# A change to a kernel

A Trainium2 kernel in Tile for eight cores. Each change is traced through the code before it is run; then its result is given, and at the end why.

## The inputs

From the reference program:

~~~python
D_MODEL = 1024
BATCH = 1
SEQ = 2048
DEPTH = 1
SSM_WIDTH = 512
SSM_GROUP = 16
SSM_GROUPS = SSM_WIDTH // SSM_GROUP
SSM_STATE = 64
ATT_HEADS = 8
ATT_HEAD_DIM = 64
ATT_WIDTH = ATT_HEADS * ATT_HEAD_DIM
KV_LATENT = 128
IDX_HEADS = 4
IDX_HEAD_DIM = 64
TOPK_MAX = 256
Q_BLOCK = 128
FFN_HIDDEN = ((-(-8 * D_MODEL // 3) + 255) // 256) * 256
IN_SIZES = (SSM_WIDTH, ATT_WIDTH, KV_LATENT, IDX_HEADS * IDX_HEAD_DIM, IDX_HEAD_DIM, IDX_HEADS, D_MODEL, D_MODEL)
D_IN = sum(IN_SIZES)
EPS = 1e-6
kernel_name = "hybrid_s5_dsa_swiglu_adaln"
~~~

## The kernel

This version passes the check below. Parts that the changes do not touch are left out, as marked.

~~~python
import math
import numpy as np
import concourse.bass as bass
from concourse import mybir
from concourse.replica_groups import PhysicalAddress, get_dma_mask_from_physical, logical_to_physical_core_id
F32 = mybir.dt.float32
BF16 = mybir.dt.bfloat16
F16 = mybir.dt.float16
ACT = mybir.ActivationFunctionType
OP = mybir.AluOpType
AX = mybir.AxisListType
CORES = ("core_a", "core_b", "hbm")
GROUPS = [list(range(8))]
EPS = 1e-6
NEG = -1.0e30
MAGIC = 12582912.0
TWO_PI = 2.0 * math.pi
D, HID, TOPK = 1024, 2816, 256
C_XS, C_Q, C_IX, C_GA = 0, 512, 1024, 1476
N_IX = 452
SPAN = 2.0 ** 13
ACC = 2.0 ** -14
DELTA = SPAN * 2.0 ** -31
QS = 256.0
NEG_S = -3.0 * SPAN
RLB = 5
NIT = 16
NST = 8
NITA = 15
RING = 6
NPRE = 4
NO_A = (2, 3, 9, 13)
def input_shard_spec():
    return {
        "w_mod": (None, None, CORES),
        "b_mod": (None, CORES),
    }
def kernel(tc, ins, outs):
    nc = tc.nc
    out = outs[0]
    vec, act, pool, pe, sp = nc.vector, nc.scalar, nc.gpsimd, nc.tensor, nc.sync
    import contextlib
    st = contextlib.ExitStack()
    with st:
        cst = st.enter_context(tc.sbuf_pool(name="cst", bufs=1))
        sml = st.enter_context(tc.sbuf_pool(name="sml", bufs=2))
        wk = st.enter_context(tc.sbuf_pool(name="wk", bufs=2))
        big = st.enter_context(tc.sbuf_pool(name="big", bufs=1))
        ring = st.enter_context(tc.sbuf_pool(name="ring", bufs=1))
        phase = contextlib.ExitStack()
        st.enter_context(phase)
        def newpool(name):
            phase.close()
            return phase.enter_context(tc.sbuf_pool(name=name, bufs=1, reuse_waits="tile"))
        er = newpool("er")
        ps = st.enter_context(tc.psum_pool(name="ps", bufs=4))
        pl = st.enter_context(tc.psum_pool(name="pl", bufs=2))
        def T(shape, dt, name, p=cst, **kw):
            return p.tile(list(shape), dt, name=name, **kw)
        def mmps(name="mm"):
            return ps.tile([128, 512], F32, name=name, tag="mm")
        def allgather(dst, src, stream=None):
            with tc.collective(replica_groups=GROUPS, shared_outs=[dst], sems=1, stream=stream) as cc:
                (r,) = cc.sems
                n = len(src.shape) - 1
                f = " ".join("abcd"[:n])
                inc = cc.remote_dma_broadcast_einops(dst, src, remote_sem=r, repeat=f"R p {f} -> S p R {f}")
                cc.wait_inc(r, inc, acquire=[dst])
        def alltoall(dst, src, stream=None):
            with tc.collective(replica_groups=GROUPS, shared_outs=[dst], sems=1, stream=stream) as cc:
                (r,) = cc.sems
                inc = cc.remote_dma_broadcast_einops(
                    dst, src, remote_sem=r, rearrange="R (S c) f -> S (R c) f", sizes={"S": 8, "R": 8})
                cc.wait_inc(r, inc, acquire=[dst])
        ET = mybir.EngineType
        start = contextlib.ExitStack()
        start.enter_context(tc.manual_schedule(engines={ET.PE, ET.Activation, ET.DVE, ET.Pool, ET.SP}))
        crw = T([8, 128], BF16, "crw")
        sp.dma_start(crw[:], ins["c"][0].rearrange("(k p) -> k p", p=128))
        pid = sp.partition_id()
        lvals = nc.inline_tensor(np.repeat(np.arange(8, dtype=np.float32)[:, None], 128, 1).reshape(8, 128, 1))
        lval = T([128, 1], F32, "lval")
        sp.dma_start(lval[:], lvals[bass.ds(pid, 1)].rearrange("o p f -> (o p) f"))
        wmod = T([128, 8, 768], BF16, "wmod", er, tag="w0")
        wmv = ins["w_mod"][0].rearrange("(k p) n -> p k n", p=128)
        sp.dma_start(wmod[:, 0:4], wmv[:, 0:4])
        act.dma_start(wmod[:, 4:8], wmv[:, 4:8])
        x_sb = T([128, 2, D], BF16, "x_sb", big)
        xv = ins["x"][0].rearrange("(t j l) d -> l j t d", l=8, j=128)
        sp.dma_start(x_sb[:], xv[bass.ds(pid, 1)].rearrange("o j t d -> (o j) t d"))
        def wview(name, c0=None, c1=None):
            v = ins[name][0]
            if c0 is not None:
                v = v[:, c0:c1]
            return v.rearrange("(k p) n -> p k n", p=128)
        wix = T([128, 8, N_IX], BF16, "wix", er)
# ... lines 97 to 100 left out
        mhalf = T([128, 8], F32, "mhalf")
# ... lines 102 to 111 left out
        def bcast(ap_1d, n, name):
            t = T([128, n], BF16, name)
            pool.dma_start(t[:], ap_1d.unsqueeze(0).broadcast_to([128, n]))
            return t
        gc = bcast(ins["kv_norm_g"][0], 128, "gc")
        gk = bcast(ins["idx_k_norm_g"][0], 64, "gk")
        def pt_(name, shape=(128, 4), p=cst):
            return T(list(shape), F32, name, p)
        def ptt(o, a, b, op):
            pool.tensor_tensor(out=o, in0=a, in1=b, op=op)
        def pts(o, a, s1, s2, o1, o2=None):
            if o2 is None:
                pool.tensor_scalar(o, a, s1, None, op0=o1)
            else:
                pool.tensor_scalar(o, a, s1, s2, op0=o1, op1=o2)
        pool.memset(wix[:, 0, 0:1], 0.0)
        sp.dma_start(wix[:], wview("w_in", C_IX, C_IX + N_IX))
        def mine(name, pat):
            v = ins[name][0].rearrange("(g s) " + pat + " -> s g " + pat, s=8)
            return v[bass.ds(pid, 1)].rearrange("o g " + pat + " -> (o g) " + pat)
# ... lines 132 to 150 left out
        idb = T([128, 128], BF16, "idb")
# ... lines 152 to 158 left out
        def rsqrt_pool(dst, src, w):
            pool.tensor_tensor(out=dst, in0=src, in1=mhalf[:, 0:w], op=OP.pow)
        tp = ps.tile([128, 512], BF16, name="tp", tag="mm")
# ... lines 162 to 180 left out
        for kh in range(2):
            pm = pl.tile([128, 1024], F32, name="pm", tag="pb")
# ... lines 183 to 187 left out
        tp2 = ps.tile([128, 512], BF16, name="tp2", tag="mm")
# ... lines 189 to 192 left out
        pvec = T([128, 46], F32, "pvec")
# ... lines 194 to 226 left out
        act.activation(dtv[:], ldt[:], ACT.Exp)
        def wtile(name, shape, view, after=None, eng=vec):
            t = T(shape, BF16, name, ring, tag="w", bufs=RING)
            if after is not None:
                eng.tensor_copy(t[:, 0, 0:1], after)
            sp.dma_start(t[:], view)
            return t
# ... lines 234 to 238 left out
        m24 = T([128, 24], BF16, "m24")
# ... lines 240 to 247 left out
        pts_ = [pl.tile([128, 1024], F32, name="pix", tag="pb") for _ in range(2)]
        trs = {}
        def xtrans(t):
            for k in range(8):
                if t == 0 and k % 2 == 0:
                    tx = mmps("tx")
                    trs[k], trs[k + 1] = tx[:, 0:256], tx[:, 256:512]
                pe.transpose(trs[k][:, 128 * t:128 * t + 128], xn[:, t, 128 * k:128 * k + 128], idf[:])
        def proj(k):
            for t in range(2):
                for i, u in enumerate((uh, ul)):
                    pe.matmul(pts_[t][:, 0:N_IX], lhsT=u[:, k, 128 * t:128 * t + 128], rhs=wix[:, k, :],
                              start=(k == 0 and i == 0), stop=(k == 7 and i == 1))
# ... lines 261 to 266 left out
        NP = 9
# ... lines 268 to 277 left out
        are, aim = svec[:, 0:4], svec[:, 4:8]
# ... lines 279 to 292 left out
        def outer(o, v, w):
            ptt(o, v.unsqueeze(1).broadcast_to([128, 4, NP]), w.unsqueeze(2).broadcast_to([128, 4, NP]), OP.mult)
# ... lines 295 to 334 left out
        def xs_proj(gp, g2):
            if g2 == 0:
                pxs.append(mmps("px"))
            g = 2 * gp + g2
            for k in range(8):
                pe.matmul(pxs[gp][:, 256 * g2:256 * g2 + 256], lhsT=wxs[:, k, 128 * g:128 * g + 128], rhs=uh[:, k, :], start=(k == 0), stop=(k == 7))
        def xs_copy(gp):
            act.copy(xst[:, 2 * gp:2 * gp + 2, :].rearrange("p a b -> p (a b)"), pxs[gp][:])
# ... lines 343 to 355 left out
        def q_squares(t):
            for h in range(4):
                act.activation(jq[:, 0:64], pts_[t][:, 128 + 64 * h:192 + 64 * h], ACT.Square, accum_out=s8[:, t, h:h + 1])
        q_squares(0)
        def inv_norm(t):
            vec.tensor_scalar(s8[:, t], s8[:, t], 1e-30, None, op0=OP.add)
            rsqrt_pool(r8[:, t], s8[:, t], 4)
        kth = ps.tile([128, 1024], F16, name="kth", tag="mm")
# ... lines 364 to 377 left out
        KT = T([128, 8, 256], F16, "KT", big, tag="KT")
# ... lines 379 to 386 left out
        def q_ops(t):
# ... lines 388 to 392 left out
            def tr(src, dst):
                th = ps.tile([128, 512], F16, name="thq", tag="mm")
                for h in range(4):
                    pe.transpose(th[:, 128 * h:128 * h + 128], src[:, h].rearrange("p a b -> p (a b)"), idh[:])
                return lambda: act.copy(dst[:, :, 128 * t:128 * t + 128], th[:].rearrange("p (h q) -> p h q", h=4))
# ... lines 398 to 403 left out
        wrow = T([128, 2, 4], F32, "wrow")
        wa = T([128, 2, 4], F32, "wa", sml)
        wsum = T([128, 2], F32, "wsum", sml)
        wn = T([128, 2, 4], F32, "wn", sml)
        lo = T([128, 2], F32, "lo", sml)
        qa[0]()
        qa[1]()
# ... lines 411 to 421 left out
        for t in range(2):
            act.activation(cnf[:, t], pts_[t][:, 0:128], ACT.Copy, scale=rc_[:, t:t + 1])
        pool.tensor_tensor(out=kvs[:, 256:512].rearrange("p (t c) -> p t c", t=2), in0=cnf[:], in1=gc[:].unsqueeze(1).broadcast_to([128, 2, 128]), op=OP.mult)
        vec.tensor_reduce(out=wsum[:], in_=wa[:], axis=AX.X, op=OP.add, apply_absolute_value=True)
        vec.tensor_scalar(wsum[:], wsum[:], gkm[:, 0:1], 8.5, op0=OP.mult, op1=OP.mult)
        vec.tensor_scalar(wsum[:], wsum[:], 1e-30, None, op0=OP.add)
        vec.reciprocal(wsum[:], wsum[:])
        for t in range(2):
            vec.tensor_scalar(wrow[:, t, :], wa[:, t, :], wsum[:, t:t + 1], SPAN * ACC / QS, op0=OP.mult, op1=OP.mult)
        wgv, wuv_ = wview("w_ffn_gate"), wview("w_ffn_up")
        wdv = ins["w_ffn_down"][0].rearrange("(k p) n -> p k n", p=128)
        ptab = nc.inline_tensor(np.repeat((2.0 ** -np.arange(NIT + 1, dtype=np.float32))[None], 128, 0))
        pw2 = T([128, NIT + 1], F32, "pw2")
        sp.dma_start(pw2[:], ptab[:, :])
        idx9 = T([128, 9], F32, "idx9")
        pool.iota(idx9[:], pattern=[[2, 9]], base=0, channel_multiplier=0, allow_small_or_imprecise_dtypes=True)
# ... lines 438 to 440 left out
        md = newpool("md")
        tiles = ((accA, 128, 1024), (accB, 256, 2048))
        steps = [0]
        def score(t, h, r0, on_pool=False):
            acc, n, tot = tiles[t]
            rs_ = 512 // n
            steps[0] += 1
            pi = mmps("pi")[:] if steps[0] % 2 else pl.tile([128, 1024], F32, name="pi", tag="pb")[:, 0:512]
            kr = KT[:, r0:r0 + rs_, 0:n]
            pe.matmul(pi, lhsT=qhT[:, h, 128 * t:128 * t + 128], rhs=kr, start=True, stop=False)
            pe.matmul(pi, lhsT=qlT[:, h, 128 * t:128 * t + 128], rhs=kr, start=False, stop=True)
            av = acc[:, r0:r0 + rs_, :].rearrange("p r j -> p (r j)")
            if on_pool:
                rl = T([128, 4, 256], F32, "rlp", md, tag=("lnr", "Ep")[h % 2])[:, 0:2].rearrange("p a b -> p (a b)")
                act.activation(rl, pi, ACT.Relu)
                pool.tensor_scalar(rl, rl, wrow[:, t, h:h + 1], None, op0=OP.mult)
                pool.tensor_tensor(out=av, in0=av, in1=rl, op=OP.add)
            else:
                rl = T([128, 512], F32, "rl", md, tag="rl", bufs=RLB)
                act.activation(rl[:], pi, ACT.Relu)
                vec.scalar_tensor_tensor(out=av, in0=rl[:], scalar=wrow[:, t, h:h + 1], in1=av, op0=OP.mult, op1=OP.add)
        todo = [(0, h, r0) for h in range(4) for r0 in (0, 4)] + [(1, h, 4) for h in range(4)]
        todo += [(1, h, r0) for h in range(4) for r0 in (0, 2)]
        def score_n(n):
            for _ in range(n):
                score(*todo.pop(0))
        crt = pt_("crt", (128, 2, 4, 16), p=md)
        crn = pt_("crn", (128, 2, 4, 16), p=md)
        def ctab(i):
            tcp = ps.tile([128, 512], BF16, name="tcp", tag="mm")
            pe.transpose(tcp[:, 0:64], crow[:, i].rearrange("p a b -> p (a b)"), idb[0:64, 0:64])
            act.copy(crt[:, i].rearrange("p g c -> p (g c)"), tcp[:, 0:64])
            act.mul(crn[:, i].rearrange("p g c -> p (g c)"), tcp[:, 0:64], -1.0)
        score_n(3)
        cth = ps.tile([128, 1024], F16, name="cth", tag="mm")
        for t in range(2):
            pe.transpose(cth[:, 128 * t:128 * t + 128], kvs[:, 256 + 128 * t:384 + 128 * t], idh[:])
        act.copy(kvs[:, 0:256], cth[:, 0:256])
        kv = T([128, 8, 512], F16, "kv", big)
        allgather(kv[:], kvs[:])
        cT = kv[:, :, 0:256]
        cN = kv[:, :, 256:512].rearrange("p r (t c) -> p r t c", t=2)
        wg = [wtile(f"wg{i}", [128, 8, 512], wview("w_in", C_GA + 512 * i, C_GA + 512 * (i + 1)), kvs[:, 0:1]) for i in range(4)]
        lng = T([128, 2, 4, 256], F32, "lng", md)
        nio = pt_("nio", (128, 256), p=md)
# ... lines 486 to 488 left out
        for hf in range(2):
            ptt(trg[:, 2 * hf:2 * hf + 2], trg[:, 2 * hf:2 * hf + 2], mg[:, hf].unsqueeze(1).broadcast_to([128, 2, 4, NP]), OP.mult)
        ptt(lb[:], lb[:], mg[:, 1, :, 1].unsqueeze(1).broadcast_to([128, 2, 4]), OP.mult)
        m8 = pt_("m8", p=md)
        pool.tensor_copy(m8[:], mg[:, 1, :, 8])
# ... lines 494 to 505 left out
        score_n(1)
        qb_copies = [qb[3](), qb[4]()]
        score_n(1)
        qb_copies[0]()
        score_n(2)
        qb_copies[1]()
        score_n(1)
        for h in range(4):
            todo.insert(2 * h + 1, (1, h, 6))
        score_n(4)
        xs_copy(1)
        score_n(4)
        ctab(0)
        score_n(3)
        ctab(1)
        score_n(5)
        accs = [a[:].rearrange("p r j -> p (r j)") for a in (accA, accB)]
        cst_t = lng
        jkA = T([128, 1024], BF16, "jkA", md, tag="rl", bufs=RLB)
        def tiny(name, w=1):
            return T([128, w], F32, name, sml, tag=name, bufs=2)
        def countA(neg_thr, c, jk=jkA):
            act.activation(jk[:], accs[0], ACT.Sign, scale=1.0 / ACC, bias=neg_thr, accum_out=c)
        cs2 = T([128, 2, 2], F32, "cs2", sml)
        for e in range(2):
            countA(nedge[:, e:e + 1], cs2[:, e, 0:1])
        act.activation(lng[:, 0], lng[:, 1], ACT.Identity, bias=actc[:, 0:1])
        lnrs = {}
        for hf in (0, 1):
            lnrs[hf] = T([128, 4, 256], F32, f"lnr{hf}", md, tag=("lnr", "Ep")[hf])
            act.activation(lnrs[hf][:], lng[:, hf], ACT.Identity, bias=actc[:, 1:2])
            act.activation(lnrs[hf][:], lnrs[hf][:], ACT.Identity, bias=actc[:, 2:3])
        lm1 = pt_("lm1", p=md)
        pts(lm1[:], lb[:, 0], -1.0, None, OP.add)
# ... lines 540 to 549 left out
        def bc16(a):
            return a.unsqueeze(2).broadcast_to([128, 4, 16])
        bbr = pt_("bbr", (128, 4, 16), p=md)
        bbi = pt_("bbi", (128, 4, 16), p=md)
# ... lines 554 to 560 left out
        WET = T([128, 4, 8, 16], BF16, "WET", md)
        WSWT = T([128, 4, 8, 16], BF16, "WSWT", md)
        WY = T([128, 4, 9, 16], BF16, "WY", md)
        WY2 = T([128, 4, 9, 16], BF16, "WY2", md)
        def pair(dst, n, terms, op):
            os_ = []
            for q, (kd, coef) in enumerate(terms):
                o = T([128, 4, 9, 16], F32, f"pr{q}", md, tag=f"pr{q}")
                ptt(o[:, :, 0:n, :], coef.unsqueeze(2).broadcast_to([128, 4, n, 16]),
                    trg[:, kd, :, 0:n].unsqueeze(3).broadcast_to([128, 4, n, 16]), OP.mult)
                os_.append(o[:, :, 0:n, :])
            ptt(dst[:], os_[0], os_[1], op)
        pair(WET, 8, ((0, bbr[:]), (1, bbi[:])), OP.subtract)
        X = T([128, 4, 256], BF16, "X", big, tag="X")
        alltoall(X[:].rearrange("p g j -> p (g j)"), xst[:].rearrange("p g j -> p (g j)"))
        pair(WSWT, 8, ((1, bbr[:]), (0, bbi[:])), OP.add)
        for hf in (0, 1):
            ptt(lng[:, hf], lng[:, hf], lnrs[hf][:], OP.subtract)
        pair(WY, 9, ((2, crt[:, 0]), (3, crt[:, 1])), OP.subtract)
        def f_cst():
            act.activation(cst_t[:], lng[:], ACT.Sin, scale=TWO_PI)
        CTt, STt = cst_t[:, 0], cst_t[:, 1]
        wide = T([128, 2048], F32, "wide", md)
        w16 = wide[:].bitcast(F16)
        y16, j16 = w16[:, 0:2048], w16[:, 2048:4096]
        def countB(thr, c):
            vec.tensor_scalar(j16, y16, thr, None, op0=OP.is_ge, op1=OP.add, accum_out=c)
        wukT = T([128, 4, 128], BF16, "wukT", md)
        qT = T([128, 4, 256], F16, "qT", md, tag="zc")
        qlat = T([128, 8, 256], F16, "qlat", big)
        qlv = qlat[:].rearrange("p (a b) j -> p a b j", b=2)
        def f_wuk():
            tw = ps.tile([128, 512], BF16, name="tw", tag="mm")
            for hp in range(4):
                pe.transpose(tw[:, 128 * hp:128 * hp + 128], wuk[:, 128 * hp:128 * hp + 128], idb[:])
            act.copy(wukT[:].rearrange("p a b -> p (a b)"), tw[:])
        pqs = {}
        def f_q(gp):
            pq = mmps("pq")
            for g2 in range(2):
                hp = 2 * gp + g2
                for k in range(8):
                    pe.matmul(pq[:, 256 * g2:256 * g2 + 256], lhsT=wq[:, k, 128 * hp:128 * hp + 128], rhs=uh[:, k, :],
                              start=(k == 0), stop=(k == 7))
            pqs[gp] = pq
        def f_qc(gp):
            act.copy(qT[:, 2 * gp:2 * gp + 2, :].rearrange("p a b -> p (a b)"), pqs[gp][:])
        def f_ql(h2, hh):
            pa = mmps("pqa")
            for i in range(2):
                hp = 2 * hh + i
                pe.matmul(pa[:, 256 * i:256 * i + 256], lhsT=wukT[64 * h2:64 * h2 + 64, hp, :],
                          rhs=qT[64 * h2:64 * h2 + 64, hp, :], start=True, stop=True)
            act.mul(qlv[:, 2 * hh:2 * hh + 2, h2, :], pa[:].rearrange("p (a j) -> p a j", a=2), 0.125)
        sga = T([128, 8, 256], BF16, "sga", big, tag="qhl")
        sgb = T([128, 8, 256], BF16, "sgb", big)
        pgs = {}
        def f_gmm(i):
            pgs[i] = pg = pl.tile([128, 1024], F32, name="pg", tag="pb")
            for f in range(4):
                for k in range(8):
                    pe.matmul(pg[:, 256 * f:256 * f + 256], lhsT=wg[i][:, k, 128 * f:128 * f + 128], rhs=uh[:, k, :],
                              start=(k == 0), stop=(k == 7))
        def f_gev(i):
            dst = (sga, sgb)[i // 2]
            act.activation(dst[:, 4 * (i % 2):4 * (i % 2) + 4, :].rearrange("p a b -> p (a b)"), pgs[i][:], ACT.Sigmoid)
        gbc = T([128, 3, D], BF16, "gbc", big)
        mrow = T([24, 128], BF16, "mrow")
        def f_row():
            tpm = ps.tile([128, 512], BF16, name="tpm", tag="mm")
            pe.transpose(tpm[0:24, 0:128], m24[:], idb[:])
            act.copy(mrow[:], tpm[0:24, 0:128])
            scr = nc.dram_tensor("gate_rows", [3, D], BF16).ap()
            sp.dma_start(scr.rearrange("i (k p) -> (i k) p", p=128), mrow[:])
            sp.dma_start(gbc[:], scr.unsqueeze(0).broadcast_to([128, 3, D]))
        wes, wps = {}, {}
        def f_we(src, nm):
            dst = T([128, 4, 128], BF16, nm, md, tag="wsw" if nm == "WSW" else nm)
            wes[nm] = dst
            tt_ = ps.tile([128, 512], BF16, name="tt_", tag="mm")
            for g in range(4):
                pe.transpose(tt_[:, 128 * g:128 * g + 128], src[:, g].rearrange("p l c -> p (l c)"), idb[:])
            wps[nm] = tt_
        def f_wec(nm):
            act.copy(wes[nm][:].rearrange("p g m -> p (g m)"), wps[nm][:])
        ss = {}
        WT = T([128, 4, 128], BF16, "WT", md)
        def f_toep():
            fpad = T([128, 4, 240], BF16, "fpad", md)
            ypad = T([128, 4, 256], BF16, "ypad", md)
            ss["pads"] = (fpad, ypad)
            pair(WY2, 9, ((3, crn[:, 0]), (2, crn[:, 1])), OP.add)
            pool.memset(fpad[:], 0.0)
            pool.memset(ypad[:], 0.0)
            ss["dgd"] = dgd = T([128, 4, 128], BF16, "dgd", md, tag="dgd")
            for g in range(4):
                pts(dgd[:, g, :], idf[:], svec[:, 8 + g:9 + g], None, OP.mult)
            pool.tensor_copy(fpad[:, :, 112:128], WET[:, :, 7, :])
            pool.tensor_copy(ypad[:, :, 128:256], WY[:, :, 0:8, :].rearrange("p g l c -> p g (l c)"))
        def f_ptz():
            (fpad, ypad), dgd = ss["pads"], ss["dgd"]
            ptz = pl.tile([128, 1024], F32, name="ptz", tag="pb")
            for g in range(4):
                for l in range(8):
                    pe.matmul(ptz[:, 128 * g:128 * g + 128], lhsT=fpad[:, g, 112 - 16 * l:240 - 16 * l],
                              rhs=ypad[:, g, 128 - 16 * l:256 - 16 * l], start=(l == 0), stop=False)
                pe.matmul(ptz[:, 128 * g:128 * g + 128], lhsT=idb[:], rhs=dgd[:, g, :], start=False, stop=True)
            act.copy(WT[:].rearrange("p g m -> p (g m)"), ptz[:, 0:512])
        def f_ep(gp):
            if gp == 0:
                ss["Ep"] = T([128, 4, 256], F32, "Ep", md, tag="Ep")
                ss["Zs"] = T([128, 4, 256], F32, "Zs", md, tag="lnr")
                pool.memset(ss["Zs"][:, :, 0:1], 0.0)
            pe1, pe2 = mmps("pe1"), mmps("pe2")
            for g2 in range(2):
                g = 2 * gp + g2
# ... lines 677 to 679 left out
            t1 = T([128, 512], F32, "t1", md, tag="rl", bufs=RLB)
            ev = ss["Ep"][:, sl].rearrange("p a b -> p (a b)")
            vec.tensor_tensor(out=ev, in0=pe1[:], in1=CTt[:, sl].rearrange("p a b -> p (a b)"), op=OP.mult)
            vec.tensor_tensor(out=t1[:], in0=pe2[:], in1=STt[:, sl].rearrange("p a b -> p (a b)"), op=OP.mult)
            ptt(ev, ev, t1[:], OP.add)
        def f_zs(gp):
            Ep, Zs = ss["Ep"], ss["Zs"]
            for g in (2 * gp, 2 * gp + 1):
                vec.tensor_tensor_scan(out=Zs[:, g, 1:256], data0=m8[:, g:g + 1].broadcast_to([128, 255]), data1=Ep[:, g, 0:255],
                                       initial=0.0, op0=OP.mult, op1=OP.add)
            if gp == 0:
                ss["zc"] = T([128, 4, 256], BF16, "zc", md, tag="zc")
                ss["zsn"] = T([128, 4, 256], BF16, "zsn", md, tag="zsn")
                pool.memset(ss["zc"][:, :, 0:1], 0.0)
                pool.memset(ss["zsn"][:, :, 0:1], 0.0)
            sl = slice(2 * gp, 2 * gp + 2)
            ptt(ss["zc"][:, sl, 1:256], Zs[:, sl, 1:256], CTt[:, sl, 0:255], OP.mult)
            ptt(ss["zsn"][:, sl, 1:256], Zs[:, sl, 1:256], STt[:, sl, 0:255], OP.mult)
        gy = T([128, 4, 256], BF16, "gy", big, tag="xst")
        def f_y(gp):
            py = mmps("py")
            for g2 in range(2):
                g = 2 * gp + g2
                o = py[:, 256 * g2:256 * g2 + 256]
                pe.matmul(o, lhsT=WT[:, g, :], rhs=X[:, g, :], start=True, stop=False)
                pe.matmul(o, lhsT=WY[:, g, 1:9, :].rearrange("p l c -> p (l c)"), rhs=ss["zc"][:, g, :], start=False, stop=False)
                pe.matmul(o, lhsT=WY2[:, g, 1:9, :].rearrange("p l c -> p (l c)"), rhs=ss["zsn"][:, g, :], start=False, stop=True)
            act.activation(gy[:, 2 * gp:2 * gp + 2, :].rearrange("p a b -> p (a b)"), py[:], ACT.Gelu_apprx_tanh)
        from functools import partial as P_
        fill = {0: [P_(f_qc, 0)], 1: [P_(f_qc, 1)], 2: [P_(f_wec, "WE"), f_cst], 3: [P_(f_wec, "WSW"), P_(f_gev, 0)],
                4: [P_(f_ql, 0, 0), P_(f_ep, 0), P_(f_ep, 1), f_toep, P_(f_gmm, 2)], 5: [P_(f_gev, 1), P_(f_gmm, 3)], 6: [],
                7: [P_(f_zs, 0)], 8: [P_(f_zs, 1)], 9: [P_(f_gev, 2), P_(f_ql, 0, 1)],
                10: [f_ptz], 11: [P_(f_gev, 3)], 12: [P_(f_ql, 1, 0), P_(f_ql, 1, 1)], 13: [P_(f_y, 0)], 14: [P_(f_y, 1)]}
        f_row()
        f_wuk()
        for gp in range(2):
            f_q(gp)
        f_we(WET, "WE")
        f_gmm(0)
        f_we(WSWT, "WSW")
        f_gmm(1)
        ttA = tiny("ttA")
        vec.tensor_scalar(y16, accs[1], 1.0 / ACC, None, op0=OP.mult)
        for e in range(2):
            countB(edges[e], cs2[:, e, 1:2])
        ge, lt_ = tiny("ge", 4), tiny("lt_", 4)
        lo2, hi2, wd2 = (tiny(nm, 2) for nm in ("lo2", "hi2", "wd2"))
        csf = cs2[:].rearrange("p e t -> p (e t)")
        vec.tensor_tensor(out=lt_[:], in0=csf, in1=cut4[:], op=OP.is_lt)
        vec.tensor_tensor(out=ge[:], in0=csf, in1=cut4[:], op=OP.is_ge)
        for m6_, on, big_ in ((m6lo, lt_, NEG), (m6hi, ge, -NEG)):
# ... lines 731 to 733 left out
        vec.tensor_tensor(out=wd2[:], in0=hi2[:], in1=lo2[:], op=OP.subtract)
        wts = [T([128, NIT + 1], F32, f"wt{t}", sml, bufs=1) for t in range(2)]
        wt1 = wts[1]
        tt1 = tiny("ttB")
        vec.scalar_tensor_tensor(out=tt1[:], in0=wd2[:, 1:2], scalar=0.5, in1=lo2[:, 1:2], op0=OP.mult, op1=OP.add)
        vec.scalar_tensor_tensor(out=ttA[:], in0=wd2[:, 0:1], scalar=-0.5, in1=lo2[:, 0:1], op0=OP.mult, op1=OP.subtract)
# ... lines 740 to 743 left out
        itA = [0]
        def stepA_count(jk=jkA):
            state[0][2] = tiny("cA")
            countA(state[0][0][:, 0:1], state[0][2][:], jk)
        def stepA():
            stepA_count()
            sg = tiny("sgA")
            act.activation(sg[:], state[0][2][:], ACT.Sign, scale=-1.0, bias=cutA[:, 0:1])
            itA[0] += 1
            nt = tiny("ntA")
            act.activation(nt[:], sg[:], ACT.Identity, scale=state[0][1][:, itA[0]:itA[0] + 1], bias=state[0][0][:, 0:1])
            state[0][0] = nt
        def stepA_less():
            wt = state[0][1]
            dl = tiny("dlA")
            vec.tensor_scalar(dl[:], state[0][2][:], cuts[0], wt[:, itA[0]:itA[0] + 1], op0=OP.is_lt, op1=OP.mult)
            state[0][2] = dl
            itA[0] += 1
        def stepA_move():
            if itA[0] < NITA:
                nt = tiny("ntA")
                vec.scalar_tensor_tensor(out=nt[:], in0=state[0][2][:], scalar=state[0][1][:, itA[0]:itA[0] + 1], in1=state[0][0][:],
                                         op0=OP.subtract, op1=OP.add)
                state[0][0] = nt
        for i in range(NIT):
            tt, wt = state[1]
            ib = i % NST
            ix = ib if ib == NST - 1 else ib + 1
            c = tiny("cB")
            countB(tt, c[:])
            stepping = i not in NO_A and itA[0] < NITA
            if stepping:
                stepA()
            dl = tiny("dlB")
            vec.tensor_scalar(dl[:], c[:], cuts[1], wt[:, ib:ib + 1], op0=OP.is_ge, op1=OP.mult)
            tn = tiny("ttB")
            vec.scalar_tensor_tensor(out=tn[:], in0=dl[:], scalar=wt[:, ix:ix + 1], in1=tt, op0=OP.subtract, op1=OP.add)
            state[1][0] = tn[:]
            if ib == NST - 1:
# ... lines 783 to 797 left out
                if i + 1 < NIT:
                    wt = T([128, NIT + 1], F32, "wtB", sml, bufs=1)
                    vec.tensor_scalar(wt[:], pw2[:], w2[:, 0:1], 0.5, op0=OP.mult, op1=OP.mult)
                    loB = l2[:]
# ... lines 802 to 805 left out
            for fn in fill.get(i, ()):
                fn()
        mbA = T([128, 1024], BF16, "mbA", big)
        mbB = T([128, 2048], BF16, "mbB", big)
        mbs = (mbA, mbB)
        counts = {}
        def finish(t):
            tot = 1024 * (t + 1)
            if t == 0:
                loA = tiny("loA")
                vec.scalar_tensor_tensor(out=loA[:], in0=state[0][0][:], scalar=-1.0, in1=state[0][2][:], op0=OP.mult, op1=OP.subtract)
                state[0] = [loA, state[0][1][:, NITA - 1:NITA]]
            lo, wd_ = state[t]
            nhi = tiny(f"nhi{t}")
            vec.tensor_scalar(nhi[:], lo[:], -1.0, wd_[:, 0:1], op0=OP.mult, op1=OP.subtract)
            hi = tiny(f"hi{t}")
            vec.tensor_scalar(hi[:], lo[:], wd_[:, 0:1], ACC, op0=OP.add, op1=OP.mult)
            low = tiny(f"low{t}")
            vec.scalar_tensor_tensor(out=low[:], in0=wd_[:, 0:1], scalar=-0.5, in1=lo[:], op0=OP.mult, op1=OP.add)
            c = tiny(f"ch{t}", t + 1)
            def count(i):
                jk = jkA if t == 1 else T([128, 1024], BF16, "jkC", at, tag="hn", bufs=2)
                act.activation(jk[:], accs[t][:, 1024 * i:1024 * i + 1024], ACT.Sign, scale=1.0 / ACC, bias=nhi[:, 0:1], accum_out=c[:, i:i + 1])
            counts[t] = count
            if t == 1:
                y = wide
                vec.scalar_tensor_tensor(out=y[:], in0=accs[t], scalar=hi[:, 0:1], in1=accs[t], op0=OP.is_ge, op1=OP.subtract, reverse1=True)
            else:
                y = T([128, 1024], F32, "yA", big, tag="KT")
                pool.tensor_scalar(y[:], accs[t], hi[:, 0:1], NEG, op0=OP.is_ge, op1=OP.mult)
                pool.tensor_tensor(out=y[:], in0=y[:], in1=accs[t], op=OP.add)
            yield
            if t == 0:
                count(0)
            rk = tiny(f"rk{t}")
            pool.tensor_scalar(rk[:], c[:, 0:1], -1.0, 2.0 * TOPK - 2.5 - tot, op0=OP.mult, op1=OP.add)
            if t == 1:
                pool.tensor_tensor(out=rk[:], in0=rk[:], in1=c[:, 1:2], op=OP.subtract)
            pool.tensor_scalar(rk[:], rk[:], 16.0, None, op0=OP.min)
            oh = tiny(f"oh{t}", 9)
            pool.tensor_scalar(oh[:], idx9[:], rk[:, 0:1], None, op0=OP.subtract)
            pool.tensor_tensor(out=oh[:], in0=oh[:], in1=oh[:], op=OP.mult)
            if t == 0:
                yield
            v9 = tiny(f"v9{t}", 9)
            vec.memset(v9[:, 8:9], NEG)
            vec.max(out=v9[:, 0:8], in_=y[:, 0:tot])
            yield
            thr = tiny(f"thr{t}")
            sel = tiny(f"sel{t}", 9)
            vec.scalar_tensor_tensor(out=sel[:], in0=oh[:], scalar=1.0, in1=v9[:], op0=OP.is_lt, op1=OP.mult, accum_out=thr[:])
            if t == 0:
                yield
            vec.scalar_tensor_tensor(out=thr[:], in0=low[:], scalar=ACC, in1=thr[:], op0=OP.mult, op1=OP.max)
            if t == 0:
                yield
            vec.tensor_scalar(mbs[t][:], accs[t], thr[:, 0:1], NEG, op0=OP.is_lt, op1=OP.mult)
        stepA_count()
        finB = finish(1)
        next(finB)
        counts[1](0)
        counts[1](1)
        warm = tiny("warm")
        act.activation(warm[:], mhalf[:, 0:1], ACT.Exp)
        stepA_less()
        stepA_move()
        wglu = [wtile(f"wglu{i}", [128, 2, 2048], wview("w_ssm_glu")[:, 2 * i:2 * i + 2, :]) for i in range(2)]
        wap = wtile("wap", [128, 4, 1024], wview("w_attn_proj"))
        wo = [wtile(f"wo{i}", [128, 4, 1024], wview("w_out")[:, 4 * i:4 * i + 4, :]) for i in range(2)]
        GY = T([128, 4, 256], BF16, "GY", big, tag="X")
        alltoall(GY[:].rearrange("p g j -> p (g j)"), gy[:].rearrange("p g j -> p (g j)"))
        yss = T([128, 8, 256], BF16, "yss", big)
        hb = T([128, 8], F32, "hb")
        pool.tensor_scalar(hb[:], pvec[:, 38:46], 0.5, None, op0=OP.mult)
        next(finB)
        def glu(f):
            pv = mmps("pv")
            for half in range(2):
                for g in range(4):
                    c0 = 1024 * half + 128 * f
                    pe.matmul(pv[:, 256 * half:256 * half + 256], lhsT=wglu[g // 2][:, g % 2, c0:c0 + 128], rhs=GY[:, g, :],
                              start=(g == 0), stop=(g == 3))
            sg = T([128, 256], F32, "sg", wk, tag="w", bufs=11)
            act.activation(sg[:], pv[:, 256:512], ACT.Tanh, scale=0.5, bias=hb[:, f:f + 1])
            sv = T([128, 256], F32, "sv", wk, tag="w", bufs=11)
            act.activation(sv[:], pv[:, 0:256], ACT.Identity, bias=pvec[:, 30 + f:31 + f])
            svs[f] = (sg, sv)
        svs = {}
        def glu_gate(f):
            sg, sv = svs.pop(f)
            pool.tensor_scalar(sg[:], sg[:], 0.5, 0.5, op0=OP.mult, op1=OP.add)
            pool.tensor_tensor(out=sv[:], in0=sg[:], in1=sv[:], op=OP.mult)
            pool.tensor_tensor(out=yss[:, f, :], in0=sv[:], in1=sga[:, f, :], op=OP.mult)
        def logits_half(n, hf):
            t, h = heads[n]
            w = (128, 256)[t]
            rsl = 512 // w
            pb = pl.tile([128, 1024], F32, name="pb", tag="pb")
            for q2 in range(2):
                r0 = (hf * 2 + q2) * rsl
                pe.matmul(pb[:, 512 * q2:512 * q2 + 512], lhsT=qlat[:, h, 128 * t:128 * t + 128],
                          rhs=cT[:, r0:r0 + rsl, 0:w], start=True, stop=True)
            hs[n].setdefault("pb", []).append(pb)
        heads = [(t, h) for t in (1, 0) for h in range(8)]
        hs = [{} for _ in heads]
        logits_half(0, 0)
        logits_half(0, 1)
        for f in range(4):
            glu(f)
            glu_gate(f)
            if f == 1:
                stepA_count()
        for _ in finB:
            pass
        stepA_less()
        stepA_move()
        for f in range(4, 8):
            glu(f)
        at = newpool("at")
        attT = T([128, 4, 256], BF16, "attT", big)
        pairs, oTs = {}, {}
        def a_mask(n):
            t, h = heads[n]
            o = hs[n]["o"] = 1024 * (n % 2) if t == 0 else 0
            ng = hs[n - 1]["ng"] if o else T([128, 2048], F32, "ng", at, tag="ng", bufs=2)
            m0 = -NEG
            for hf, pb in enumerate(hs[n]["pb"]):
                m1 = T([128, 1], F32, "m1", sml, tag="m1", bufs=6)
                vec.tensor_tensor_reduce(out=ng[:, o + 1024 * hf:o + 1024 * hf + 1024], in0=pb[:], in1=mbs[t][:, 1024 * hf:1024 * hf + 1024],
                                         scale=-1.0, scalar=m0, op0=OP.add, op1=OP.min, accum_out=m1[:])
                m0 = m1[:, 0:1]
            hs[n].update(ng=ng, m=m0)
        def a_exp(n):
            t, h = heads[n]
            tot = 1024 * (t + 1)
            if n % 2 == 0:
                pairs[n // 2] = dict(Z=T([128, 2], F32, "Z", sml, tag="Z", bufs=3), PT=T([128, 16, 2, 128], F16, "PT", at, tag="PT", bufs=2))
            o = hs[n]["o"]
            P = hs[n - 1]["P"] if o else T([128, 2048], F16, "P", at, tag="P", bufs=2)
            act.activation(P[:, o:o + tot], hs[n]["ng"][:, o:o + tot], ACT.Exp, scale=-1.0, bias=hs[n]["m"],
                           accum_out=pairs[n // 2]["Z"][:, n % 2:n % 2 + 1])
            hs[n]["P"] = P
        def a_trans(n):
            t, h = heads[n]
            hs[n]["tr"] = []
            for k8 in range(t + 1):
                tr = ps.tile([128, 8, 128], F16, name="tr", tag="mm")
                o = hs[n]["o"] + 1024 * k8
                for j in range(8):
                    pe.transpose(tr[:, j, :], hs[n]["P"][:, o + 128 * j:o + 128 * j + 128], idh[:])
                hs[n]["tr"].append(tr)
        def a_evict(n, dve=False):
            t, h = heads[n]
            for k8, tr in enumerate(hs[n]["tr"]):
                o = pairs[n // 2]["PT"][:, 8 * k8:8 * k8 + 8, n % 2, :]
                if dve or (k8 if t == 1 else n % 2) == 0:
                    vec.tensor_copy(o, tr[:])
                else:
                    act.copy(o, tr[:])
        def a_sums(p):
            z = pairs[p]
            vec.reciprocal(z["Z"][:], z["Z"][:])
            dgz = T([128, 2, 128], F16, "dgz", sml)
            for i in range(2):
                pool.tensor_scalar(dgz[:, i, :], idh[:], z["Z"][:, i:i + 1], None, op0=OP.mult)
            z["dgz"] = dgz
        def a_bcast(p):
            z = pairs[p]
            z["pz"] = pz = mmps("pz")
            pe.matmul(pz[:, 0:256], lhsT=ones_h[:], rhs=z["dgz"][:].rearrange("p h q -> p (h q)"), start=True, stop=True)
            z["zb"] = T([128, 256], F32, "zb", at, tag="zb", bufs=2)
        def a_zcopy(p):
            z = pairs[p]
            act.copy(z["zb"][:], z["pz"][:, 0:256])
        def a_values(p):
            t = heads[2 * p][0]
            z = pairs[p]
            nkt = 8 * (t + 1)
            z["po"] = po = mmps("po")
            for kt in range(nkt):
                cw = cN[:, kt, 0, :] if t == 0 else cN[:, kt // 2, kt % 2, :]
                pe.matmul(po[:, 0:256], lhsT=cw, rhs=z["PT"][:, kt].rearrange("p h q -> p (h q)"), start=(kt == 0), stop=(kt == nkt - 1))
        def a_scale(p):
            t = heads[2 * p][0]
            z = pairs[p]
            if t not in oTs:
                oTs[t] = T([128, 8, 128], F16, "oT", at, tag="oT", bufs=2)
            zb = z["zb"]
            h0 = heads[2 * p][1]
            vec.tensor_tensor(out=oTs[t][:, h0:h0 + 2, :].rearrange("p h q -> p (h q)"), in0=z["po"][:, 0:256], in1=zb[:], op=OP.mult)
        def a_out(t):
            pu = mmps("pu")
            for h in range(8):
                pe.matmul(pu[64 * (h % 2):64 * (h % 2) + 64, 128 * (h // 2):128 * (h // 2) + 128],
                          lhsT=wuv[:, 64 * h:64 * h + 64], rhs=oTs[t][:, h, :], start=True, stop=True)
            act.copy(attT[:, :, 128 * t:128 * t + 128], pu[:].rearrange("p (a q) -> p a q", a=4))
        mg_ = T([128, 8, 256], BF16, "mrg", at)
        h = T([128, 2, D], F32, "h", big, tag="accB")
        u2s = [T([128, 4, 256], BF16, "u2a", big, tag="KT"), T([128, 4, 256], BF16, "u2b", big, tag="qhl")]
        def u2(k, c0, c1):
            return u2s[k // 4][:, k % 4, c0:c1]
        ms = {}
        def f32tmp():
            return T([128, 1024], F32, "tg", at, tag="tg")
        def m_pp(t):
            ms["pp"] = {f: mmps("pp") for f in ((0, 4, 6) if t == 0 else (0, 4))}
            for f in range(8):
                f0 = max(i for i in ms["pp"] if i <= f)
                for k in range(4):
                    pe.matmul(ms["pp"][f0][:, 128 * (f - f0):128 * (f - f0) + 128], lhsT=wap[:, k, 128 * f:128 * f + 128], rhs=attT[:, k, 128 * t:128 * t + 128],
                              start=(k == 0), stop=(k == 3))
        def m_mix(t):
            tmp = f32tmp()
            ts_ = slice(128 * t, 128 * t + 128)
            tv = tmp[:].rearrange("p (f q) -> p f q", f=8)
            for i, pp in ms["pp"].items():
                n = 4 if i == 0 or t == 1 else 2
                fs = slice(i, i + n)
                vec.tensor_tensor(out=tv[:, fs], in0=pp[:, 0:128 * n].rearrange("p (f q) -> p f q", f=n), in1=sgb[:, fs, ts_], op=OP.mult)
                (pool if i == 0 or t == 1 else vec).tensor_tensor(out=mg_[:, fs, ts_], in0=tv[:, fs], in1=yss[:, fs, ts_], op=OP.add)
        def m_wo(t, c0, c1):
            b0 = 512 * (c0 // 512) if t == 1 else c0
            if c0 == b0:
                ms[t, b0] = pl.tile([128, 1024], F32, name="pw", tag="pb") if t == 1 else mmps("pw")
            for k in range(8):
                pe.matmul(ms[t, b0][:, c0 - b0:c1 - b0], lhsT=mg_[:, k, 128 * t:128 * t + 128],
                          rhs=wo[k // 4][:, k % 4, c0:c1], start=(k == 0), stop=(k == 7))
        def m_res(t, c0, c1):
            if c0 == 0:
                ms["v", t] = T([128, 2], F32, "r2v", sml, tag=f"r2v{t}")
            cs = slice(c0, c1)
            vec.tensor_tensor(out=h[:, t, cs], in0=ms[t, c0][:, 0:c1 - c0], in1=gbc[:, 0, cs], op=OP.mult)
            (pool if t == 1 else vec).tensor_tensor(out=h[:, t, cs], in0=h[:, t, cs], in1=x_sb[:, t, cs], op=OP.add)
        def m_sq(t, q, c0, c1):
            sqh = T([128, 768], BF16, "sqh", at, tag="sqh")
            act.activation(sqh[:, 0:c1 - c0], h[:, t, c0:c1], ACT.Square, scale=D ** -0.5, accum_out=ms["v", t][:, q:q + 1])
        def m_norm(t):
            v = ms["v", t]
            vec.tensor_scalar(v[:, 0:1], v[:, 0:1], v[:, 1:2], EPS, op0=OP.add, op1=OP.add)
            r = T([128, 1], F32, "r2", sml, tag=f"r2r{t}")
            rsqrt_pool(r[:], v[:, 0:1], 1)
            hn = T([128, D], BF16, "hn", at, tag="hn", bufs=2)
            if t == 1:
                act.activation(hn[:], h[:, t, :], ACT.Copy, scale=r[:, 0:1])
            else:
                vec.tensor_scalar(hn[:], h[:, t, :], r[:, 0:1], None, op0=OP.mult)
            ms["hn"] = hn
        def m_u2t(t):
            ms["tu"] = []
            for a in range(2):
                tu = ps.tile([128, 512], BF16, name="tu", tag="mm")
                for k in range(4):
                    pe.transpose(tu[:, 128 * k:128 * k + 128], ms["hn"][:, 512 * a + 128 * k:512 * a + 128 * k + 128], idb[:])
                ms["tu"].append(tu)
        def m_u2e(t):
            for k in range(8):
                o, i_ = u2(k, 128 * t, 128 * t + 128), ms["tu"][k // 4][:, 128 * (k % 4):128 * (k % 4) + 128]
                if (k >= 4) != (t == 1):
                    act.activation(o, i_, ACT.Identity, scale=a2[:, k:k + 1], bias=shift2[:, k:k + 1])
                else:
                    vec.tensor_scalar(o, i_, a2[:, k:k + 1], shift2[:, k:k + 1], op0=OP.mult, op1=OP.add)
        def gup(ch):
            w = T([128, 2, 8, 256], BF16, "wgu", ring, tag="w", bufs=RING)
            sp.dma_start(w[:, 0], wgv[:, :, 256 * ch:256 * ch + 256])
            sp.dma_start(w[:, 1], wuv_[:, :, 256 * ch:256 * ch + 256])
            return w
# ... lines 1072 to 1145 left out
        def ffn1(i):
            pf = mmps("pf")
            for q in range(2):
                for k in range(8):
                    pe.matmul(pf[:, 128 * q:128 * q + 128], lhsT=wgu[i // 2][:, q, k, 128 * (i % 2):128 * (i % 2) + 128],
                              rhs=u2(k, 128, 256), start=(k == 0), stop=(k == 7))
            sl_ = T([128, 256], F32, "sl_", wk, tag="w", bufs=11)
            act.activation(sl_[:, 0:128], pf[:, 0:128], ACT.Silu)
            act.copy(sl_[:, 128:256], pf[:, 128:256])
            pool.tensor_tensor(out=hid1[:, i, :], in0=sl_[:, 0:128], in1=sl_[:, 128:256], op=OP.mult)
# ... lines 1156 to 1232 left out
        def phys(arm, r):
            return logical_to_physical_core_id(arm.logical - arm.logical % 8 + r, arm.node_id_4)
# ... lines 1235 to 1257 left out
~~~

## The check

Each version is built for the chip and then run in the instruction-level simulator with its race detector on. The run must end, and the outputs must be finite and agree with the reference within bounds. A version can fail by a data race, a semaphore race, a deadlock, NaN or inf, wrong values, a read of memory that it has not written, or a refusal by the build. The simulator fills memory that was never written with NaN and refuses most reads of bytes that still belong to an earlier tile. Tile gives a tile its slot at its first write; tiles of one tag take their slots in the order in which the code first writes them, while other ready work may be reordered; a deadlock over slots is found when the kernel is built.

## Change 1, to the kernel above

~~~diff
--- before.py
+++ after.py
@@ -29,7 +29,7 @@
 NITA = 15
 RING = 6
 NPRE = 4
-NO_A = (2, 3, 9, 13)
+NO_A = (2, 3, 11, 12)
 def input_shard_spec():
     return {
         "w_mod": (None, None, CORES),
@@ -466,6 +466,21 @@
                 score(*todo.pop(0))
         crt = pt_("crt", (128, 2, 4, 16), p=md)
         crn = pt_("crn", (128, 2, 4, 16), p=md)
+        wukT = T([128, 4, 128], BF16, "wukT", md)
+        def f_wuk():
+            tw = ps.tile([128, 512], BF16, name="tw", tag="mm")
+            for hp in range(4):
+                pe.transpose(tw[:, 128 * hp:128 * hp + 128], wuk[:, 128 * hp:128 * hp + 128], idb[:])
+            act.copy(wukT[:].rearrange("p a b -> p (a b)"), tw[:])
+        gbc = T([128, 3, D], BF16, "gbc", big)
+        mrow = T([24, 128], BF16, "mrow")
+        def f_row():
+            tpm = ps.tile([128, 512], BF16, name="tpm", tag="mm")
+            pe.transpose(tpm[0:24, 0:128], m24[:], idb[:])
+            act.copy(mrow[:], tpm[0:24, 0:128])
+            scr = nc.dram_tensor("gate_rows", [3, D], BF16).ap()
+            sp.dma_start(scr.rearrange("i (k p) -> (i k) p", p=128), mrow[:])
+            sp.dma_start(gbc[:], scr.unsqueeze(0).broadcast_to([128, 3, D]))
         def ctab(i):
             tcp = ps.tile([128, 512], BF16, name="tcp", tag="mm")
             pe.transpose(tcp[:, 0:64], crow[:, i].rearrange("p a b -> p (a b)"), idb[0:64, 0:64])
@@ -518,6 +533,8 @@
         ctab(0)
         score_n(3)
         ctab(1)
+        f_row()
+        f_wuk()
         score_n(5)
         accs = [a[:].rearrange("p r j -> p (r j)") for a in (accA, accB)]
         cst_t = lng
@@ -577,6 +594,7 @@
         for hf in (0, 1):
             ptt(lng[:, hf], lng[:, hf], lnrs[hf][:], OP.subtract)
         pair(WY, 9, ((2, crt[:, 0]), (3, crt[:, 1])), OP.subtract)
+        pair(WY2, 9, ((3, crn[:, 0]), (2, crn[:, 1])), OP.add)
         def f_cst():
             act.activation(cst_t[:], lng[:], ACT.Sin, scale=TWO_PI)
         CTt, STt = cst_t[:, 0], cst_t[:, 1]
@@ -585,15 +603,9 @@
         y16, j16 = w16[:, 0:2048], w16[:, 2048:4096]
         def countB(thr, c):
             vec.tensor_scalar(j16, y16, thr, None, op0=OP.is_ge, op1=OP.add, accum_out=c)
-        wukT = T([128, 4, 128], BF16, "wukT", md)
         qT = T([128, 4, 256], F16, "qT", md, tag="zc")
         qlat = T([128, 8, 256], F16, "qlat", big)
         qlv = qlat[:].rearrange("p (a b) j -> p a b j", b=2)
-        def f_wuk():
-            tw = ps.tile([128, 512], BF16, name="tw", tag="mm")
-            for hp in range(4):
-                pe.transpose(tw[:, 128 * hp:128 * hp + 128], wuk[:, 128 * hp:128 * hp + 128], idb[:])
-            act.copy(wukT[:].rearrange("p a b -> p (a b)"), tw[:])
         pqs = {}
         def f_q(gp):
             pq = mmps("pq")
@@ -624,15 +636,6 @@
         def f_gev(i):
             dst = (sga, sgb)[i // 2]
             act.activation(dst[:, 4 * (i % 2):4 * (i % 2) + 4, :].rearrange("p a b -> p (a b)"), pgs[i][:], ACT.Sigmoid)
-        gbc = T([128, 3, D], BF16, "gbc", big)
-        mrow = T([24, 128], BF16, "mrow")
-        def f_row():
-            tpm = ps.tile([128, 512], BF16, name="tpm", tag="mm")
-            pe.transpose(tpm[0:24, 0:128], m24[:], idb[:])
-            act.copy(mrow[:], tpm[0:24, 0:128])
-            scr = nc.dram_tensor("gate_rows", [3, D], BF16).ap()
-            sp.dma_start(scr.rearrange("i (k p) -> (i k) p", p=128), mrow[:])
-            sp.dma_start(gbc[:], scr.unsqueeze(0).broadcast_to([128, 3, D]))
         wes, wps = {}, {}
         def f_we(src, nm):
             dst = T([128, 4, 128], BF16, nm, md, tag="wsw" if nm == "WSW" else nm)
@@ -649,7 +652,6 @@
             fpad = T([128, 4, 240], BF16, "fpad", md)
             ypad = T([128, 4, 256], BF16, "ypad", md)
             ss["pads"] = (fpad, ypad)
-            pair(WY2, 9, ((3, crn[:, 0]), (2, crn[:, 1])), OP.add)
             pool.memset(fpad[:], 0.0)
             pool.memset(ypad[:], 0.0)
             ss["dgd"] = dgd = T([128, 4, 128], BF16, "dgd", md, tag="dgd")
@@ -706,12 +708,39 @@
                 pe.matmul(o, lhsT=WY2[:, g, 1:9, :].rearrange("p l c -> p (l c)"), rhs=ss["zsn"][:, g, :], start=False, stop=True)
             act.activation(gy[:, 2 * gp:2 * gp + 2, :].rearrange("p a b -> p (a b)"), py[:], ACT.Gelu_apprx_tanh)
         from functools import partial as P_
+        yss = T([128, 8, 256], BF16, "yss", big)
+        hb = T([128, 8], F32, "hb")
+        wglu = []
+        warm = T([128, 1], F32, "warm", sml)
+        def f_wglu():
+            wglu.extend(wtile(f"wglu{i}", [128, 2, 2048], wview("w_ssm_glu")[:, 2 * i:2 * i + 2, :]) for i in range(2))
+        def f_exch():
+            act.activation(warm[:], mhalf[:, 0:1], ACT.Exp)
+            ss["GY"] = GY = T([128, 4, 256], BF16, "GY", big, tag="X")
+            alltoall(GY[:].rearrange("p g j -> p (g j)"), gy[:].rearrange("p g j -> p (g j)"))
+            pool.tensor_scalar(hb[:], pvec[:, 38:46], 0.5, None, op0=OP.mult)
+        def glu(f):
+            pv = mmps("pv")
+            for half in range(2):
+                for g in range(4):
+                    c0 = 1024 * half + 128 * f
+                    pe.matmul(pv[:, 256 * half:256 * half + 256], lhsT=wglu[g // 2][:, g % 2, c0:c0 + 128], rhs=ss["GY"][:, g, :],
+                              start=(g == 0), stop=(g == 3))
+            sg = T([128, 256], F32, "sg", wk, tag="w", bufs=11)
+            act.activation(sg[:], pv[:, 256:512], ACT.Tanh, scale=0.5, bias=hb[:, f:f + 1])
+            sv = T([128, 256], F32, "sv", wk, tag="w", bufs=11)
+            act.activation(sv[:], pv[:, 0:256], ACT.Identity, bias=pvec[:, 30 + f:31 + f])
+            svs[f] = (sg, sv)
+        svs = {}
+        def glu_gate(f):
+            sg, sv = svs.pop(f)
+            pool.tensor_scalar(sg[:], sg[:], 0.5, 0.5, op0=OP.mult, op1=OP.add)
+            pool.tensor_tensor(out=sv[:], in0=sg[:], in1=sv[:], op=OP.mult)
+            pool.tensor_tensor(out=yss[:, f, :], in0=sv[:], in1=sga[:, f, :], op=OP.mult)
         fill = {0: [P_(f_qc, 0)], 1: [P_(f_qc, 1)], 2: [P_(f_wec, "WE"), f_cst], 3: [P_(f_wec, "WSW"), P_(f_gev, 0)],
-                4: [P_(f_ql, 0, 0), P_(f_ep, 0), P_(f_ep, 1), f_toep, P_(f_gmm, 2)], 5: [P_(f_gev, 1), P_(f_gmm, 3)], 6: [],
-                7: [P_(f_zs, 0)], 8: [P_(f_zs, 1)], 9: [P_(f_gev, 2), P_(f_ql, 0, 1)],
-                10: [f_ptz], 11: [P_(f_gev, 3)], 12: [P_(f_ql, 1, 0), P_(f_ql, 1, 1)], 13: [P_(f_y, 0)], 14: [P_(f_y, 1)]}
-        f_row()
-        f_wuk()
+                4: [P_(f_ql, 0, 0), P_(f_ep, 0), P_(f_ep, 1), P_(f_gmm, 2), f_toep], 5: [P_(f_gev, 1), P_(f_gmm, 3)], 6: [P_(f_zs, 0)],
+                7: [P_(f_zs, 1), P_(f_ql, 0, 1)], 8: [P_(f_gev, 2), f_ptz], 9: [P_(f_ql, 1, 0)], 10: [P_(f_gev, 3), f_wglu], 11: [P_(f_y, 0)],
+                12: [P_(f_y, 1), P_(f_ql, 1, 1), f_exch], 14: [P_(glu, 0), P_(glu_gate, 0)], 15: [P_(glu, 1), P_(glu_gate, 1)]}
         for gp in range(2):
             f_q(gp)
         f_we(WET, "WE")
@@ -860,42 +889,14 @@
             if t == 0:
                 yield
             vec.tensor_scalar(mbs[t][:], accs[t], thr[:, 0:1], NEG, op0=OP.is_lt, op1=OP.mult)
-        stepA_count()
+        stepA()
         finB = finish(1)
         next(finB)
         counts[1](0)
         counts[1](1)
-        warm = tiny("warm")
-        act.activation(warm[:], mhalf[:, 0:1], ACT.Exp)
-        stepA_less()
-        stepA_move()
-        wglu = [wtile(f"wglu{i}", [128, 2, 2048], wview("w_ssm_glu")[:, 2 * i:2 * i + 2, :]) for i in range(2)]
         wap = wtile("wap", [128, 4, 1024], wview("w_attn_proj"))
         wo = [wtile(f"wo{i}", [128, 4, 1024], wview("w_out")[:, 4 * i:4 * i + 4, :]) for i in range(2)]
-        GY = T([128, 4, 256], BF16, "GY", big, tag="X")
-        alltoall(GY[:].rearrange("p g j -> p (g j)"), gy[:].rearrange("p g j -> p (g j)"))
-        yss = T([128, 8, 256], BF16, "yss", big)
-        hb = T([128, 8], F32, "hb")
-        pool.tensor_scalar(hb[:], pvec[:, 38:46], 0.5, None, op0=OP.mult)
         next(finB)
-        def glu(f):
-            pv = mmps("pv")
-            for half in range(2):
-                for g in range(4):
-                    c0 = 1024 * half + 128 * f
-                    pe.matmul(pv[:, 256 * half:256 * half + 256], lhsT=wglu[g // 2][:, g % 2, c0:c0 + 128], rhs=GY[:, g, :],
-                              start=(g == 0), stop=(g == 3))
-            sg = T([128, 256], F32, "sg", wk, tag="w", bufs=11)
-            act.activation(sg[:], pv[:, 256:512], ACT.Tanh, scale=0.5, bias=hb[:, f:f + 1])
-            sv = T([128, 256], F32, "sv", wk, tag="w", bufs=11)
-            act.activation(sv[:], pv[:, 0:256], ACT.Identity, bias=pvec[:, 30 + f:31 + f])
-            svs[f] = (sg, sv)
-        svs = {}
-        def glu_gate(f):
-            sg, sv = svs.pop(f)
-            pool.tensor_scalar(sg[:], sg[:], 0.5, 0.5, op0=OP.mult, op1=OP.add)
-            pool.tensor_tensor(out=sv[:], in0=sg[:], in1=sv[:], op=OP.mult)
-            pool.tensor_tensor(out=yss[:, f, :], in0=sv[:], in1=sga[:, f, :], op=OP.mult)
         def logits_half(n, hf):
             t, h = heads[n]
             w = (128, 256)[t]
@@ -910,15 +911,13 @@
         hs = [{} for _ in heads]
         logits_half(0, 0)
         logits_half(0, 1)
-        for f in range(4):
+        for f in range(2, 4):
             glu(f)
             glu_gate(f)
-            if f == 1:
-                stepA_count()
+            if f == 2:
+                stepA()
         for _ in finB:
             pass
-        stepA_less()
-        stepA_move()
         for f in range(4, 8):
             glu(f)
         at = newpool("at")
~~~

### Trace

1. Hunks in order.
 - `NO_A` becomes (2, 3, 11, 12).
 - `wukT`, `f_wuk`, `gbc`, `mrow` and `f_row` are defined earlier (pools md, big, cst; PSUM tag "mm").
 - `f_row()` and `f_wuk()` are called after `ctab(1)`.
 - `pair(WY2, ...)` moves from `f_toep` to just after `pair(WY, ...)` (tags pr0, pr1).
 - The GLU definitions, `yss`, `hb`, `warm`, `f_wglu` and `f_exch` move before the loop (ring tag "w", big tag "X", wk tag "w").
 - `fill` is re-timed: `f_toep`, `f_zs`, `f_ptz`, `f_ql`, `f_gev(2)`, `f_gev(3)`, `f_y`, `f_wglu`, `f_exch`, and `glu` with `glu_gate` at 14 and 15.
 - `stepA_count`/`stepA_less`/`stepA_move` after the loop become `stepA()` twice.
 - GLU loops now run over f = 2, 3 and then 4 to 7.

2. Bisection count. Does tile A still get the same number of steps? The loop has 16 trips and four exclusions both before and after, so `itA[0]` is 12 at the end. Two `stepA()` calls give 13 and 14, where the two less/move pairs also gave 13 and 14. The move pair computes nt + (c < cut)·wt[i] − wt[i+1]. `stepA` computes nt + sign(cutA − c)·wt[i+1]. With wt halving per column (`pw2` is 2^-k) both are ±wt[i+1]. The same form served the other 12 steps. The lines that build `state` and `cutA` are partly left out, but no hunk edits them. `finish(0)` reads `state[0][2]` as a step difference, so it needs a later `stepA_less`; that lies in left-out lines and was needed before too. No fault here.

3. Early `f_row` and `f_wuk`. They read `m24`, `idb` and `wuk`, all made before this region. Each takes one "mm" buffer and evicts it at once by `act.copy`, so the four buffers rotate normally among the `pi` tiles. `gbc`, `mrow` and `wukT` keep their own tags and sizes, so space does not grow. `f_ql` reads `wukT` at trip 4, long after. This closes.

4. `WY2`. It reads `crn[:, 0]` and `crn[:, 1]`, written by `act.mul` in `ctab(0)` and `ctab(1)`, both called earlier. It reads kinds 2 and 3 of `trg`, already scaled by `mg`. pr0 and pr1 are each reused after the last `ptt` of `pair(WY)` on the same engine, with tracked dependencies. `WY2` is next read by `f_y`. Sound.

5. PSUM before and in the loop. At loop entry "mm" holds pq0, pq1 and two `tt_`: four of four. `f_qc` frees one at trips 0 and 1, `f_wec` at 2 and 3. "pb" holds pg0 and pg1; `f_gev(0)` at 3 precedes `f_gmm(2)` at 4, `f_gev(1)` precedes `f_gmm(3)` at 5, `f_gev(2)` precedes `f_ptz` at 8. At trip 4 `f_toep` after `f_gmm(2)` only swaps Pool work with PE work. `f_ptz` at 8 reads `fpad`, `ypad` and `dgd`, which Pool wrote at trip 4, ahead of `f_zs` at 6. Balanced.

6. `f_zs` and the shared slot. `qT = T([128, 4, 256], F16, "qT", md, tag="zc")` and `ss["zc"] = T([128, 4, 256], BF16, "zc", md, tag="zc")` share one tag in `md`, opened with `bufs=1`. One slot: `zc` cannot have it until every reader of `qT` is done. The readers are the matmuls in `f_ql`, `rhs=qT[64 * h2:64 * h2 + 64, hp, :]`, in four calls: (0,0), (0,1), (1,0), (1,1). The first write of `zc` is `pool.memset(ss["zc"][:, :, 0:1], 0.0)` in `f_zs(0)`.

7. The earlier order by hand. PE: `f_ql(0,0)` at 4, `f_ql(0,1)` at 9, `f_ptz` at 10, `f_ql(1,0)` and `f_ql(1,1)` at 12, `f_y(0)` at 13. Pool stops at the memset from trip 7 until PE has finished trip 12. None of those PE items needs `zc`, so the slot is freed, Pool fills `zc`, and `f_y(0)` proceeds. It stalls but resolves.

8. The new order by hand. PE: `f_ql(0,0)` at 4, `f_ql(0,1)` at 7, `f_ptz` at 8, `f_ql(1,0)` at 9, `f_y(0)` at 11, then at 12 `f_y(1)` and only then `f_ql(1,1)`. The fill entry reads `12: [P_(f_y, 1), P_(f_ql, 1, 1), f_exch]`. `f_y(0)` issues its first matmul (WT, X), and its second has `rhs=ss["zc"][:, g, :]`. That matmul waits for Pool's `ptt` into `zc`, queued behind the memset. The memset waits for the slot, which waits for the `qT` matmuls of `f_ql(1,1)`. Those stand behind `f_y(0)` and `f_y(1)` on PE. The chain closes on itself: PE `f_y(0)` → Pool `zc` → release of `qT` → PE `f_ql(1,1)` → PE `f_y(0)`.

9. Can PE take `f_ql(1,1)` first? `start.enter_context(tc.manual_schedule(engines={ET.PE, ET.Activation, ET.DVE, ET.Pool, ET.SP}))` fixes the written order on PE, and no printed line closes `start`. A close could stand in left-out lines. If it did before this loop, the scheduler could hoist `f_ql(1,1)`: `py` gets its first write from the WT matmul without `zc`, so "mm" tag order would not stop `pqa`, and the cycle would dissolve. The printed code speaks for order still being fixed here: `f_q` is split from `f_qc` and `f_we` from `f_wec`, with evictions placed by trip. The Trainium skill's "TensorE: Matmul & The Clock Gate" says that matmuls start and complete in program order and only weight loads are pulled ahead, so the hardware does not break the cycle.

10. GLU and exchange. `f_exch` writes `GY` under tag "X" after `f_y(1)`, the last reader of `X`, so that slot order is right. `wglu` follows the four `wg` tiles in the ring and precedes `wap` and `wo`, as before. `hb` is written by Pool in `f_exch` before `glu(0)` at 14, and `warm` is only a table warm-up. `ss["GY"]` is set at trip 12 before its reads at 14. `glu` writes `svs`, defined before its first call. `yss` columns 0 to 3 are gated once each, as before. Nothing further fails, but `gy` depends on `f_y`, so all of this lies behind step 8.

11. Weighing. The arithmetic, the PSUM rotation and the moved tiles hold. The one fault is the swap of `f_ql(1,1)` behind `f_y` while `zc` reuses the slot of `qT`. With PE in written order it occurs on every schedule, and it would be met at build. The reservation is the unseen extent of `manual_schedule`. The forecast is a deadlock over the "zc" slot.

Verdict before the run: it deadlocks (chance of passing: 17 in 100).

### Result

The version deadlocked.

~~~text
concourse.bass_interp.DeadlockException: Deadlock detected!
Tile zc_1214 (needed by I-1216, InstMemset from kernel.py::695) is waiting for a slot of tag 'zc' (without tag= or offset=, a tile's tag is its name) of pool 'md' (bufs=1); all of that tag's slots are held by qT_885.
Tile wgu_2048 (needed by I-2049, InstDMACopy from kernel.py::1068) is waiting for a slot of tag 'w' of pool 'ring' (bufs=6); all of that tag's slots are held by wap_1470, wglu0_1333, wglu1_1335, wgu_2008, wo0_1472, wo1_1474.
If the tiles on a line above must be live at the same time, raise bufs= for their tag or give some of them another tag.
Core 0, ins I-1217, InstMemset from kernel.py::696 deadlocked waiting for instruction I-1216, InstMemset from kernel.py::695 to start in instruction I-1217
Core 0, ins I-1218, InstTensorTensor from kernel.py::121 deadlocked waiting for instruction I-1217, InstMemset from kernel.py::696 to start in instruction I-1218
Core 0, ins I-1219, InstTensorTensor from kernel.py::121 deadlocked waiting for instruction I-1218, InstTensorTensor from kernel.py::121 to start in instruction I-1219
Core 0, ins I-1247, InstTensorTensor from kernel.py::121 deadlocked waiting for instruction I-1219, InstTensorTensor from kernel.py::121 to start in instruction I-1247
Core 0, ins I-1345, InstMatmult from kernel.py::707 deadlocked waiting for instruction I-1216, InstMemset from kernel.py::695 to complete in instruction I-1345
Core 0, ins I-1345, InstMatmult from kernel.py::707 deadlocked waiting for instruction I-1218, InstTensorTensor from kernel.py::121 to complete in instruction I-1345
Core 0, ins I-1346, InstMatmult from kernel.py::708 deadlocked waiting for instruction I-1217, InstMemset from kernel.py::696 to complete in instruction I-1346
Core 0, ins I-1346, InstMatmult from kernel.py::708 deadlocked waiting for instruction I-1219, InstTensorTensor from kernel.py::121 to complete in instruction I-1346
[cut]
~~~

## Trying a fix

Steps 6 to 8 found this fault: `zc_1214` is the tile whose memset I-1216 (line 695) waits, `qT_885` the holder, and I-1345 (line 707) the `f_y(0)` matmul ahead of `f_ql(1,1)`. The `wgu_2048` line follows from it. The list is cut.

~~~diff
--- before.py
+++ after.py
@@ -740,6 +740,6 @@
         fill = {0: [P_(f_qc, 0)], 1: [P_(f_qc, 1)], 2: [P_(f_wec, "WE"), f_cst], 3: [P_(f_wec, "WSW"), P_(f_gev, 0)],
                 4: [P_(f_ql, 0, 0), P_(f_ep, 0), P_(f_ep, 1), P_(f_gmm, 2), f_toep], 5: [P_(f_gev, 1), P_(f_gmm, 3)], 6: [P_(f_zs, 0)],
-                7: [P_(f_zs, 1), P_(f_ql, 0, 1)], 8: [P_(f_gev, 2), f_ptz], 9: [P_(f_ql, 1, 0)], 10: [P_(f_gev, 3), f_wglu], 11: [P_(f_y, 0)],
-                12: [P_(f_y, 1), P_(f_ql, 1, 1), f_exch], 14: [P_(glu, 0), P_(glu_gate, 0)], 15: [P_(glu, 1), P_(glu_gate, 1)]}
+                7: [P_(f_zs, 1), P_(f_ql, 0, 1)], 8: [P_(f_gev, 2), f_ptz], 9: [P_(f_ql, 1, 0), P_(f_ql, 1, 1)], 10: [P_(f_gev, 3), f_wglu], 11: [P_(f_y, 0)],
+                12: [P_(f_y, 1), f_exch], 14: [P_(glu, 0), P_(glu_gate, 0)], 15: [P_(glu, 1), P_(glu_gate, 1)]}
         for gp in range(2):
             f_q(gp)
~~~

All four `f_ql` calls now precede `f_y(0)` on PE, and none reads `zc`, so the slot of `qT` is released. `f_ptz` needs only Pool work queued before the stalled memset. Two `pqa` tiles in trip 9 rotate through four "mm" buffers, each evicted by `act.mul`; no space is added. The remaining risk is a second fault in the earlier exchange, the weight ring or left-out lines, hidden so far; it looks small. Chance of passing: 86 in 100.

The patched version passed the check.

The pass confirms that the circle is gone and that no second fault that the check can see stood behind it; the patched version was not run on a chip. The patch cures the fault: the order among the tensor engine's instructions now lets the slot go. It gives up only the change's place for `f_ql(1,1)`, trip 12. Pool's memset at trip 6 still waits for trip 9. A tag of its own for `ss["zc"]` would be another place to mend, at the cost of space in `md`.

## Why change 1 failed

The deciding rule is that a slot passes to its tag's next tile only after the last use of the tile that holds it. It applies to `qT` and `zc` through the `bufs=1` of pool `md` and the shared tag "zc". Before the change, the written order kept these lines safe: trip 12 held `f_ql(1,0)` and `f_ql(1,1)`, and both `f_y` calls came at 13 and 14.

On a chip. The build stops while the instructions are being ordered, so no program exists and nothing reaches a chip.

The trace in hindsight. The forecast before the first run was right. Steps 6 to 8 decided it and hold: the shared slot, the earlier order that stalls but resolves, and the new order that closes on itself.

The stuck wait on the ring was no separate fault: it went away with the circle, while the patched version keeps the ring lines, in agreement with step 10.

Step 9 left open whether the written order still bound the tensor engine in this loop; the result settles that nothing hoisted `f_ql(1,1)`. Steps 2 and 9 rested partly on left-out lines; the patched version keeps the arithmetic of step 2 and passes.

To carry over. When work is re-timed across a loop under a fixed order, list every slot that passes from one tile to a later one, and check that no use of the earlier tile waits, by its place in its engine's queue or through other engines, for an instruction that needs the later tile.
